# A change to a kernel

A Trainium2 kernel in raw Bass. Each change is traced through the code before it is run; then its result is given, and at the end why.

## The inputs

From the reference program:

~~~python
D_MODEL = 1024
BATCH = 1
SEQ = 256
DEPTH = 1
MEM_LEN = 256
ROPE_THETA = 500000.0
EPS = 1e-6
NEG = -1e30
Q_BLOCK = 128
N_BRANCH = 3
BRANCH_WIDTH = 512
A_HEADS = 8
A_HEAD_DIM = 64
A_ROT = A_HEAD_DIM // 4
IDX_HEADS = 8
IDX_DIM = 64
IDX_ROT = IDX_DIM // 4
TOPK_MAX = 256
B_HEADS = 8
B_NOPE = 64
B_ROPE = 32
B_VDIM = 64
B_QK = B_NOPE + B_ROPE
B_Q_RANK = 384
B_KV_RANK = 256
M_HEADS = 4
M_HEAD_DIM = 128
SPLITS = (
    A_HEADS * A_HEAD_DIM,
    A_HEADS * A_HEAD_DIM,
    A_HEADS * A_HEAD_DIM,
    IDX_HEADS * IDX_DIM,
    IDX_DIM,
    IDX_HEADS,
    BRANCH_WIDTH,
    B_Q_RANK,
    B_KV_RANK,
    B_ROPE,
    BRANCH_WIDTH,
    M_HEADS * M_HEAD_DIM,
    BRANCH_WIDTH,
    N_BRANCH * D_MODEL,
)
D_IN = (4 * A_HEADS * A_HEAD_DIM + IDX_DIM + IDX_HEADS + BRANCH_WIDTH
        + B_Q_RANK + B_KV_RANK + B_ROPE + BRANCH_WIDTH
        + M_HEADS * M_HEAD_DIM + BRANCH_WIDTH + N_BRANCH * D_MODEL)
CHUNK = 64
DA_HEADS = 4
DA_QK_DIM = D_MODEL // 16
def setup_inputs(seed=0):
    out = dict(first_inputs(seed))
    for name, value in second_inputs(seed + 1).items():
        if name != "x":
            out[name + "_2"] = value
    return out
def setup_inputs(seed=0):
    import zlib
    import numpy as np
    out = dict(_drawn_inputs(seed))
    spreads = {}
    factors = {'g_qn_a': 4.446,
     'g_kn_a': 7.616,
     'g_cq': 5.809,
     'g_ckv': 5.054,
     'g_qn_b': 5.232,
     'g_kn_b': 5.168,
     'g_mem': 8.0,
     'g_qn_m': 6.777,
     'g_kn_m': 7.871,
     'da_out_norm_2': 2.77,
     'norm_cross_2': 8.0,
     'norm_mem_2': 4.029,
     'cross_q_norm_2': 8.0,
     'cross_k_norm_2': 5.317,
     'b_group_2': 28.64,
     'b_expert_2': 29.377,
     'gla_out_norm_2': 4.15,
     'norm_ffn_2': 8.0}
    for name, (base, spread) in spreads.items():
        noise = np.random.default_rng([zlib.crc32(name.encode()), seed]).standard_normal(out[name].shape)
        drawn = base * np.exp(spread * noise) if base else spread * noise
        out[name] = __import__('jax').numpy.asarray(drawn.astype(out[name].dtype))
    for name, factor in factors.items():
        out[name] = (out[name] * factor).astype(out[name].dtype)
    return out
~~~

## The kernel

This version passes the check below. Parts that the changes do not touch are left out, as marked.

~~~python
import math
from contextlib import ExitStack
import numpy as np
import concourse.bass as bass
from concourse import mybir
F32 = mybir.dt.float32
I32 = mybir.dt.int32
BF16 = mybir.dt.bfloat16
U32 = mybir.dt.uint32
ALU = mybir.AluOpType
ACT = mybir.ActivationFunctionType
AX_X = mybir.AxisListType.X
P = 128
D = 1024
S = 256
TT = S // P
KD = D // P
# ... lines 18 to 27 left out
GROUP = 4
# ... lines 29 to 36 left out
PJ_QA, PJ_KA, PJ_VA, PJ_QI, PJ_KI, PJ_WI, PJ_CKV, PJ_KR, PJ_CQ, PJ_QM, PJ_W = 0, 512, 1024, 1536, 2048, 2112, 2120, 2376, 2408, 2792, 3304
GC_NORM, GC_MEM, GC_MIX, GC_CROSS, GC_MEM2, GC_CQ, GC_CKV, GC_GATEB, GC_FFN, GC_N = 0, 8, 16, 24, 32, 40, 43, 45, 47, 55
GB_A, GB_B, GB_M, GB_DA, GB_DAO, GB_GLAO, GB_X, GB_ROUTE, GB_LAM, GB_N = 0, 128, 320, 576, 704, 832, 960, 1472, 1508, 1764
def two_block_layer(nc, A, out):
    ctx = ExitStack()
    with ctx:
        def sb(name, cols, dt=F32, parts=P):
            return ctx.enter_context(nc.sbuf_tensor(name, [parts, cols], dt))
        def sem(name):
            return ctx.enter_context(nc.semaphore(name))
        ring = sb("ring", RING * SLOT)
        PJ = sb("PJ", 2 * SLOT)
        BIG1 = sb("BIG1", 3072 + 1024 + TT * D)
        ZT = BIG1[:, 0:3072]
# ... lines 51 to 56 left out
        XT = BIG2[:, 3328:5376]
# ... lines 58 to 60 left out
        R5 = sb("R5", 4096)
        SQE = sb("SQE", SLOT)
        ident = sb("ident", P)
        MASKS = sb("MASKS", S + 3 * P)
        causal, past, future, ones = MASKS[:, 0:S], MASKS[:, S:S + P], MASKS[:, S + P:S + 2 * P], MASKS[:, S + 2 * P:]
        before = sb("before", P, BF16)
# ... lines 67 to 81 left out
        SME = SQE[:, 2048:4096]
        SM, EX = SME[:, 0:1024], SME[:, 1024:2048]
# ... lines 84 to 88 left out
        RS = sb("RS", 32)
# ... lines 90 to 94 left out
        def kt(ap, k):
            return ap.rearrange("p (k s) -> p k s", k=k)
        X3, R1v, R3v = v2(X), v2(R1), v2(R3)
        ZTv = v2(ZT)
        XT3, R2T = kt(XT[:, :], KD), kt(R2[:, :], KD)
        PJ3 = PJ[:, 0:TT * PJ_W].rearrange("p (t n) -> p t n", t=TT)
        QB = R4[:, :].rearrange("p (t n) -> p t n", t=TT)
        KB = R2[:, 0:1536].rearrange("p (t h d) -> p t h d", t=TT, h=8)
        KNB = R3[:, 0:1024].rearrange("p (t h d) -> p t h d", t=TT, h=8)
# ... lines 104 to 110 stand in the diff
        QMT, KMT = kt(R5[:, 0:1024], 4), kt(R5[:, 1024:2048], 4)
        IX3, SEL3 = v2(IX, S), v2(SEL, S)
        DQ, DK, DV, GV, GG = (PJ[:, i * 1024:(i + 1) * 1024].rearrange("p (t n) -> p t n", t=TT) for i in range(5))
        KNZ, KPZ, QLZ = (kt(ZT[:, i * 1024:(i + 1) * 1024], 4) for i in range(3))
        QP, QN, KE = (kt(PJ[:, 5120 + i * 512:5632 + i * 512], 2) for i in range(3))
        KEN = PJ[:, 6656:7680].rearrange("p (c n d) -> p c n d", c=2, n=4)
        ATT = R5[:, 3072:4096].rearrange("p (t h q) -> p t h q", t=TT, h=4)
# ... lines 118 to 152 left out
        block_chunks = ["mv", "qi", "qm"] + gate_chunks + ["wout0", "wout1", "ckv0", "dq", "dk", "gv", "ckv1", "gg"]
        WS = slots[RING - 1]
        S_a, S_b = (WS[:, 1024 * i:1024 + 1024 * i].rearrange("p (k n) -> p k n", k=4) for i in range(2))
        T_x, T_mem2 = (t.rearrange("p (i k q) -> p i k q", i=4, k=4) for t in (WS[:, 2048:4096], R5[:, 2048:4096]))
        def quarters(T3):
            return [[T3[:, 4 * i:4 * i + 4, j * P:(j + 1) * P] for j in range(2)] for i in range(2)]
# ... lines 159 to 165 stand in the diff
        small_landed = sem("small_landed")
        pos_landed = sem("pos_landed")
# ... lines 168 to 189 left out
        pads_cleared = sem("pads_cleared")
# ... lines 191 to 317 left out
        def wait_full(eng, key):
            if key in acc_no:
                n = acc_no[key]
                eng.wait_ge(acc_full[n % 2], n // 2 + 1)
                return ACC[n % 2]
            b, n = aux_no[key]
            eng.wait_ge(aux_full[b], n + 1)
            return AUX[b]
        def wait_drained(eng, key):
            if key in acc_no:
                n = acc_no[key]
                eng.wait_ge(acc_free[n % 2], n // 2 + 1)
            else:
                b, n = aux_no[key]
                eng.wait_ge(aux_free[b], n + 1)
        def free_sem(key):
            return acc_free[acc_no[key] % 2] if key in acc_no else aux_free[aux_no[key][0]]
        units = {
# ... lines 336 to 342 left out
        first_unit, n_units = {}, 0
# ... lines 344 to 346 left out
        def keys_of(t):
            return P if t == 0 else S
        def buf(T, u):
            return T[:, (u % 2) * 512:(u % 2) * 512 + 512]
# ... lines 351 to 405 left out
        def _(pe):
# ... lines 407 to 413 left out
            def aux(b, key):
                n = aux_uses[b]
                aux_uses[b] += 1
                aux_no[key] = (b, n)
                if n:
                    pe.wait_ge(aux_free[b], n)
                return AUX[b], aux_full[b]
# ... lines 421 to 423 left out
            def project(name, lhs, k=KD, a=0, width=512, key=None, between=None, after=None, ready=None):
                if name == "mk":
                    pe.wait_ge(first_landed, 16)
                else:
                    wait_chunk(name)
                bank, full = acc(key or name)
                w = slot_of(name)
                for t in range(TT):
                    if t and between:
                        between()
                    for i in range(k):
                        if (name, t, i) == ("mk", 0, 4):
                            wait_chunk(name)
                        if ready and t == 0:
                            ready(i)
                        mm = nc.tensor.matmul(bank[:, t * 512:t * 512 + width], lhs[:, i, t * P:(t + 1) * P],
                                              w[:, i, a:a + width], start=(i == 0), stop=(i == k - 1))
                        if (t, i) == (TT - 1, k - 1):
                            mm.then_inc(full, 1)
                        if after:
                            after(t * k + i + 1, TT * k)
                last_job[name] = key or name
            def project_t(name, rhs, tiles=4, m=P, after=None, k=KD, a=0, key=None):
                wait_chunk(name)
                bank, full = acc(key or name)
                w = slot_of(name)
                for j in range(tiles):
                    for i in range(k):
                        mm = nc.tensor.matmul(bank[0:m, j * S:(j + 1) * S], w[:, i, a + j * P:a + j * P + m],
                                              rhs[:, i, :], start=(i == 0), stop=(i == k - 1))
                        if (j, i) == (tiles - 1, k - 1):
                            mm.then_inc(full, 1)
# ... lines 456 to 458 left out
            def project_rows(names, lhs, key, before=lambda t, h: None, by_half=False, order=range(KD), ready=lambda i: None):
                for t in range(TT):
                    for h in range(2):
                        before(t, h)
                        if by_half:
                            bank, full = acc((key, t, h))
                        elif h == 0:
                            bank, full = acc((key, t))
# ... lines 467 to 474 left out
                        if by_half or h:
                            mm.then_inc(full, 1)
                for h in range(2):
                    last_job[names[h]] = (key, TT - 1, h) if by_half else (key, TT - 1)
            def turn(b, key):
                bank, full = aux(b, key)
                for j, src in enumerate(jobs[key]):
                    mm = nc.tensor.transpose(bank[0:src.shape[1], j * P:(j + 1) * P], src, ident[:, :])
                mm.then_inc(full, 1)
# ... lines 484 to 487 left out
                        turn(spread * t + g, (name, t, g))
            def wait_turned(name, tiles=range(TT)):
# ... lines 490 to 500 stand in the diff
                        bank, full = aux(SB0 + u % 2, ("S", u))
                        for i in range(2):
                            mm = score(bank[:, i * nk:(i + 1) * nk], t, h, i, nk)
                        mm.then_inc(full, 1)
                    if 2 <= s < U + 2:
                        u = first_unit[name] + s - 2
                        t, h = units[name][s - 2]
                        nk = keys_of(t)
                        pe.wait_ge(normed, u + 1)
                        bank, full = aux(TB, ("T", u))
# ... lines 511 to 516 left out
                        mm.then_inc(full, 1)
                    if s >= 3:
# ... lines 519 to 522 left out
                        bank, full = aux(OB, ("O", u))
# ... lines 524 to 539 left out
                        mm.then_inc(full, 1)
# ... lines 541 to 577 left out
            def spread(name, a, b, begin=0, ready=()):
                at = [a]
                def after(done, total):
# ... lines 581 to 584 left out
                    while at[0] < upto:
                        attend(name, at[0], at[0] + 1)
                        at[0] += 1
                return after
            def plain_score(queries, keys):
                return lambda o, t, h, i, nk: nc.tensor.matmul(o, queries(t, h, i), keys(h, i, nk), start=True, stop=True)
            def cross_score(o, t, h, i, nk):
# ... lines 592 to 607 stand in the diff
            pe.wait_ge(mem_landed, 16)
            for t, g in ((0, 0), (0, 1), (1, 0)):
                turn(2 * t + g, ("mem", t, g))
            pe.wait_ge(gains_landed, 16 * len(gains))
            bank, full = aux(3, "gains")
            nc.tensor.transpose(bank[:, 0:GC_N], GR[:, :], ident[0:GC_N, 0:GC_N]).then_inc(full, 1)
# ... lines 614 to 634 left out
            project("ukv", CKVT, k=2, a=512, width=512, key="ukv1")
            pe.wait_ge(roped, 1)
            for t in range(TT):
                turn(t, ("qi", t))
                turn(2 + t, ("ki", t))
            project("qa", XT3)
# ... lines 641 to 655 stand in the diff
            for t in range(TT):
                turn(t, ("qa", t))
                turn(2 + t, ("ka", t))
            tiles = [(name, t) for t in range(TT) for name in ("qa", "ka")]
            project_t("zb", XT3, after=spread("A", 0, 11, begin=7, ready=tiles + ["va"]))
            project_blocks("qm", XT3, T_x, x0_sums)
# ... lines 662 to 686 left out
            wait_drained(pe, ("O", first_unit["A"] + 7))
            for h in range(2):
                project_t("wb0", YT[:, 0:4, :], k=4, a=512 * h, key=f"wb0{h}")
            for n in (1, 2):
                project_blocks(f"gate{n}0", XT3, T_x, x0_sums, turned=True)
                project_blocks(f"gate{n}1", XT3, T_x, x0_sums, turned=True)
                wait_drained(pe, ("O", first_unit["ABM"[n]] + len(units["ABM"[n]]) - 1))
# ... lines 694 to 701 left out
            project_blocks("wout0", R1T, T_x, merged_sums, after=lambda done: pe.wait_ge(merged_ready, 2) if done == 4 else None)
# ... lines 703 to 709 left out
            bank, full = acc("gate_z")
# ... lines 711 to 713 left out
            mm.then_inc(full, 1)
# ... lines 715 to 721 left out
            bank, full = aux(3, "kend")
            for t in range(TT):
                for h in range(2):
                    mm = nc.tensor.transpose(bank[:, (2 * t + h) * P:(2 * t + h + 1) * P], KE[:, h, t * P:(t + 1) * P],
                                             ident[:, :])
# ... lines 727 to 739 stand in the diff
                turn(2 + t, ("dk", t))
            def make_states():
                wait_drained(pe, "kend")
                wait_drained(pe, "gv")
                for c in range(3):
                    bank, full = aux(c, ("state", c))
# ... lines 746 to 748 left out
                    mm.then_inc(full, 1)
            def finish_gla():
                wait_drained(pe, ("intra", 1))
                wait_drained(pe, ("state", 2))
                for t in range(TT):
                    bank, full = aux(2 + t, ("gla", t))
# ... lines 755 to 764 left out
                    mm.then_inc(full, 1)
            project("dv", XT3, between=finish_gla, after=lambda done, total: make_states() if done == 4 else None)
            for t in range(TT):
                wait_drained(pe, ("dq", t))
# ... lines 769 to 823 left out
            def score_experts(t):
                bank, full = aux(3, ("router", t))
# ... lines 826 to 830 left out
                mm.then_inc(full, 1)
            def count_before(t):
                pe.wait_ge(route_ready, t + 1)
                bank, full = aux(3, ("ranks", t))
# ... lines 835 to 899 left out
            bank, full = aux(3, "totals")
# ... lines 901 to 995 left out
        def _(sp):
# ... lines 997 to 1001 left out
            for c, (name, width, parts) in enumerate(chunks):
                if slot_before[c]:
                    wait_full(sp, last_job[slot_before[c]])
                for first, src in parts:
                    k, n = src.shape[1], src.shape[2]
                    dst = slot_of(name)[:, 0:k, first:first + n]
                    if c == 0:
                        sp.dma_start(dst[:, 0:4, :], src[:, 0:4, :]).then_inc(first_landed, 16)
                        dst, src = dst[:, 4:KD, :], src[:, 4:KD, :]
# ... lines 1011 to 1016 left out
                if name == "wout0":
                    wait_full(sp, "gate21")
                    sp.dma_start(v2(XT), rows(A["mem_2"])).then_inc(mem2_landed, 16)
            wait_full(sp, ("mix", 1, 1))
            wait_full(sp, ("mix", 1, 0))
            for name, a, b in (("w_group_2", 32, 36), ("w_expert_2", 0, 32)):
                sp.dma_start(kt(WR, KD)[:, :, a:b], A[name][0].rearrange("(k p) n -> p k n", p=P)).then_inc(router_landed, 16)
            for g in range(GROUPS):
                for kind in range(3):
                    for e in range(GROUP):
# ... lines 1027 to 1036 left out
                        elif n == 5:
                            wait_full(sp, ("S", first_unit["C"] + 3))
                            wait_full(sp, ("T", first_unit["C"] + 3))
# ... lines 1040 to 1065 left out
            with sp.If(fullest > CAP):
                sp.wait_ge(moe_down[1], GROUPS)
                for w, dst, landed in ((WG, all_gates[0], 0), (WU, all_gates[1], 1), (WD, all_down, 2)):
                    sp.dma_start(dst, w[0].rearrange("(p k) n -> p k n", p=P)).then_inc(all_landed[landed], 16)
# ... lines 1070 to 1081 left out
        def _(pool):
            steps = [0]
            def link(ins):
                steps[0] += 1
                ins.then_inc(pool_steps, 1)
                pool.wait_ge(pool_steps, steps[0])
# ... lines 1088 to 1104 left out
            g.affine_select(out=past[:, :], in_=past[:, :], compare_op=ALU.is_ge, fill=0.0, base=0,
                            pattern=[[1, P]], channel_multiplier=-1)
            g.affine_select(out=future[:, :], in_=future[:, :], compare_op=ALU.is_gt, fill=0.0, base=0,
                            pattern=[[-1, P]], channel_multiplier=1)
            link(g.affine_select(out=before[:, :], in_=before[:, :], compare_op=ALU.is_gt, fill=0.0, base=0,
                                 pattern=[[1, P]], channel_multiplier=-1))
# ... lines 1111 to 1117 stand in the diff
                       .unsqueeze(1).unsqueeze(1).broadcast_to([P, groups, 2, half]) for c in (160, 128)]
                n = groups * 2 * half
                xc, xs = (ROT[:, i * 256:i * 256 + n].rearrange("p (g a d) -> p g a d", g=groups, a=2) for i in range(2))
# ... lines 1121 to 1159 left out
            wait_drained(pool, "qi")
# ... lines 1161 to 1179 left out
            for t in range(TT):
                rope(heads(PJ3, t, PJ_QA, 16, 64), t, 0, 8, 2, 16)
            g.memset(SMALL[:, 73:74], 0.0).then_inc(roped, 1)
            for name in ["qm"] + gate_chunks[0:3]:
# ... lines 1184 to 1190 stand in the diff
                weight_sums(name)
            wait_full(pool, ("x1", 1, 1))
            wait_full(pool, ("x1", 1, 0))
            g.memset(ZT[:, :], 0.0).then_inc(pads_cleared, 1)
            g.memset(KEN, 0.0).then_inc(pads_cleared, 1)
            for name in ("dq", "dk"):
# ... lines 1197 to 1202 left out
            g.tensor_tensor(KE, kt(GK, 2), kt(EE, 2), ALU.mult).then_inc(gla_products, 1)
# ... lines 1204 to 1213 left out
        def _(act):
            a_ = nc.scalar
            steps = [0]
            def link(ins):
                steps[0] += 1
                ins.then_inc(act_steps, 1)
                act.wait_ge(act_steps, steps[0])
# ... lines 1221 to 1228 left out
            def square_heads(src, dst, w):
# ... lines 1230 to 1232 left out
                a_.activation(dst, src, ACT.Square, scale=w ** -0.5).then_inc(squares_ready, 1)
            def drain(key, pairs):
                bank = wait_full(act, key)
                for dst, src in pairs:
                    last = a_.activation(dst, src(bank), ACT.Copy)
                last.then_inc(free_sem(key), 1)
            def by_token(T3, c, width=512):
                return [(T3[:, t, c:c + width], lambda b, t=t: b[:, t * 512:t * 512 + width]) for t in range(TT)]
            def drain_turned(key, dst, n, rows_=P):
# ... lines 1242 to 1252 stand in the diff
                    if s < U:
                        u = first_unit[name] + s
                        nk = keys_of(units[name][s][0])
# ... lines 1256 to 1261 left out
                    if s >= 2:
# ... lines 1263 to 1268 left out
                        a_.activation(buf(PT, u)[:, 0:n], bank[:, 0:n], ACT.Copy).then_inc(free_sem(("T", u)), 1)
# ... lines 1270 to 1274 left out
            a_.activation(trig[:, 128:192], trig[:, 64:128], ACT.Sin).then_inc(trig_ready, 1)
            def drain_mem(key, c):
# ... lines 1277 to 1280 left out
                last.then_inc(free_sem(key), 1)
# ... lines 1282 to 1288 left out
            drain("cq", by_token(PJ3, PJ_CQ, 384))
            drain("small", by_token(PJ3, PJ_KI, 360))
# ... lines 1291 to 1299 left out
            drain("uq0", by_token(QB, 0))
            drain("uq1", by_token(QB, 512, 256))
            wait_drained(act, "uq1")
            square_heads(QB, SQ[:, 0:1536].rearrange("p (t n) -> p t n", t=TT), 96)
            for g in range(2):
# ... lines 1305 to 1323 stand in the diff
            square_heads(PJ3[:, :, 0:1024], SQ[:, :].rearrange("p (t n) -> p t n", t=TT), 64)
            drain("va", by_token(PJ3, PJ_VA))
            def tanh_of(key, dst, cols_=lambda b: b[:, :], done=None):
                bank = wait_full(act, key)
# ... lines 1328 to 1334 stand in the diff
            wait_drained(act, "qm")
            square_heads(PJ3[:, :, PJ_QM:PJ_QM + 512], SQ[:, 0:1024].rearrange("p (t n) -> p t n", t=TT), 128)
            for t in range(TT):
                for h in range(2):
                    drain_turned(("qb", t, h), QBT[:, 4 * h:4 * h + 4, :], 4, 96)
                    drain_turned(("kb", t, h), KBT[:, 4 * h:4 * h + 4, :], 4, 96)
            soften("B")
            tanh_of("zm", ZT[:, 2048:3072])
            for t in range(TT):
                drain_turned(("qm", t), QMT, 4)
                drain_turned(("km", t), KMT, 4)
            def tanh_gate(c):
                wait_drained(act, gate_chunks[c])
                a_.activation(TH[c % 2], TH[c % 2], ACT.Tanh, scale=0.5).then_inc(gate_tanh, 1)
# ... lines 1349 to 1358 left out
            def drain_mem2(key, T3, c):
# ... lines 1360 to 1363 left out
                last.then_inc(free_sem(key), 1)
# ... lines 1365 to 1371 left out
            drain("gr", [(GRT[:, :], lambda b: b[0:16, 0:S])])
            bank = wait_full(act, "gqk")
            a_.activation(GQ, bank[:, 0:512], ACT.Copy, scale=64 ** -0.5)
            a_.activation(GK, bank[:, 512:1024], ACT.Copy).then_inc(free_sem("gqk"), 1)
# ... lines 1376 to 1379 left out
            last.then_inc(free_sem("gate_z"), 1)
# ... lines 1381 to 1383 left out
            a_.activation(LA, LA, ACT.Ln, bias=1.0).then_inc(decay_a, 1)
# ... lines 1385 to 1388 left out
            a_.activation(EL, LSUM, ACT.Exp).then_inc(decay_e, 1)
            wait_drained(act, "dk")
            wait_drained(act, "dq")
            square_heads(PJ[:, 0:2048], SQ[:, :], 64)
            scale_mem2("ckv1", R1v, 512)
            act.wait_ge(gla_products, 1)
# ... lines 1395 to 1403 stand in the diff
            act.wait_ge(heads_normed, 6)
            for t in range(TT):
                drain(("gla", t), [(OG[:, t, :], lambda b: b[:, :])])
# ... lines 1407 to 1409 left out
            drain("dv", by_token(DV, 0))
# ... lines 1411 to 1415 left out
            for k in range(2):
                wait_drained(act, ("O", first_unit["C"] - 1 - k))
            square_heads(MIXA, SQ[:, 0:1024].rearrange("p (t n) -> p t n", t=TT), 128)
            for h in (1, 0):
                for t in range(TT):
                    drain_turned(("mix", t, h), XT3[:, 4 * h:4 * h + 4, :], 4)
# ... lines 1422 to 1426 left out
            for t in range(TT):
                for h in range(2):
# ... lines 1429 to 1431 left out
                    drain(key, [(CQN[:, t, h * 512:(h + 1) * 512], lambda b: b[:, 0:512])])
                    if (t, h) == (1, 0):
                        for k in range(TT):
                            for g in range(2):
                                drain_turned(("xk", k, g), CK8[:, 4 * g:4 * g + 4, :], 4)
                        for g in range(2):
                            drain_turned(("xq", 0, g), CQ8[:, 4 * g:4 * g + 4, :], 4)
            for g in range(2):
                drain_turned(("xq", 1, g), CQ8[:, 4 * g:4 * g + 4, :], 4)
# ... lines 1441 to 1451 left out
            for h in range(2):
                drain_turned(("x3", 0, h), X3T[:, 4 * h:4 * h + 4, :], 4)
            square_x3(1, 0)
            scale_rows(0)
            drain_turned(("x3", 1, 0), X3T[:, 0:4, :], 4)
            square_x3(1, 1)
            drain_turned(("x3", 1, 1), X3T[:, 4:8, :], 4)
            scale_rows(1)
            act.wait_ge(route_exp, 1)
            a_.activation(R_exp, R_dif, ACT.Exp).then_inc(route_exp, 1)
# ... lines 1462 to 1466 left out
            for g in range(GROUPS):
                act.wait_ge(moe_gate, g + 1)
                a_.activation(M_gated, AUX[2][:, :], ACT.Tanh, scale=0.5).then_inc(moe_tanh, 1)
# ... lines 1470 to 1473 left out
                a_.activation(M_place, AUX[3][:, 0:256], ACT.Copy).then_inc(moe_picks_t, 1)
# ... lines 1475 to 1477 left out
                for h in range(2 if g < GROUPS - 1 else 1):
                    act.wait_ge(moe_down[h], g + 1)
                    a_.activation(M_o[:, h * 512:(h + 1) * 512], AUX[2 + h][:, :], ACT.Copy).then_inc(moe_out[h], 1)
                load_after(g, 2)
            with act.If(fullest > CAP):
                with act.Fori(0, N_EXPERTS * TT) as u:
                    act.wait_ge(all_gate, u + 1)
                    a_.activation(M_gated, AUX[0][:, :], ACT.Tanh, scale=0.5).then_inc(all_tanh, 1)
# ... lines 1486 to 1493 left out
        def _(dve):
            v = nc.vector
            steps = [0]
            def link(ins):
                steps[0] += 1
                ins.then_inc(dve_steps, 1)
                dve.wait_ge(dve_steps, steps[0])
            def rsqrt(n, src, out=None):
# ... lines 1502 to 1509 left out
                for k in range(3):
# ... lines 1511 to 1515 left out
                    dst = y if k < 2 else RS[:, 0:n] if out is None else out
# ... lines 1517 to 1520 left out
            def norm_rows(n, src, dst, squared, col=64):
                dve.wait_ge(rows_squared, squared)
                rsqrt(2, SMALL[:, col:col + 2])
                for t in range(TT):
                    v.tensor_scalar(dst[:, t, :], src[:, t, :], RS[:, t:t + 1], None, ALU.mult).then_inc(rows_normed, 1)
            def norm_tile(t, src, dst, squared):
                dve.wait_ge(rows_squared, squared)
                rsqrt(1, SMALL[:, 64 + t:65 + t])
                v.tensor_scalar(dst[:, t, :], src[:, t, :], RS[:, 0:1], None, ALU.mult).then_inc(rows_normed, 1)
            def drain_rows(name, dst, gain, tiles=range(TT), table=GC):
                for t in tiles:
                    for h in range(2):
                        key = (name, t, h)
                        bank = wait_full(dve, key)
                        v.tensor_tensor(dst[:, 4 * h:4 * h + 4, t * P:(t + 1) * P],
                                        bank[:, :].rearrange("p (k q) -> p k q", k=4),
                                        table[:, gain + 4 * h:gain + 4 * h + 4].unsqueeze(2).broadcast_to([P, 4, P]),
                                        ALU.mult).then_inc(free_sem(key), 1)
# ... lines 1539 to 1550 left out
            def gain_heads(view, c, factor=None):
                h, w = view.shape[1], view.shape[2]
                gb = GB[:, c:c + w].unsqueeze(1).broadcast_to([P, h, w])
                if factor is None:
                    return v.tensor_tensor(view, view, gb, ALU.mult)
                return v.scalar_tensor_tensor(out=view, in0=view, scalar=factor, in1=gb, op0=ALU.mult, op1=ALU.mult)
            def hv(ap, h):
                return ap.rearrange("p (h w) -> p h w", h=h)
# ... lines 1559 to 1568 stand in the diff
                    ins = v.tensor_scalar(m, b, scales[name], None, ALU.mult)
                else:
                    ins = v.scalar_tensor_tensor(out=m, in0=b, scalar=scales[name],
                                                 in1=mask.unsqueeze(1).broadcast_to([P, 2, nk]), op0=ALU.mult, op1=ALU.add)
                ins.then_inc(free_sem(("S", u)), 1)
                wait_drained(dve, ("S", u))
                v.tensor_reduce(stat(u, 0), m, AX_X, ALU.max, negate=True).then_inc(masked, 1)
            def normalize(name, u, t, h):
# ... lines 1577 to 1585 left out
                else:
                    v.tensor_tensor(e, e, stat(u, 2).unsqueeze(2).broadcast_to([P, 2, nk]), ALU.mult).then_inc(normed, 1)
            def take_output(name, u, t, h):
                bank = wait_full(dve, ("O", u))
                free = free_sem(("O", u))
# ... lines 1591 to 1602 left out
            def attention(name, a=0, b=None):
                U = len(units[name])
# ... lines 1605 to 1608 left out
            def combine(name, outs, parts=range(4)):
# ... lines 1610 to 1617 left out
                for part in parts:
# ... lines 1619 to 1626 left out
                    elif part == 2:
                        link(v.tensor_tensor(o22, m7, o21, ALU.add))
                        v.tensor_tensor(o21, o22, m4, ALU.subtract)
                        v.tensor_tensor(o22, m5, o22, ALU.add).then_inc(free_sem((name, "low")), 1)
                    else:
                        wait_full(dve, name)
                        v.tensor_tensor(o12, m3, o12, ALU.add).then_inc(free_sem(name), 1)
# ... lines 1634 to 1647 left out
            def silu_t(key, dst):
# ... lines 1649 to 1651 left out
                v.scalar_tensor_tensor(out=dst, in0=dst, scalar=1.0, in1=bank[:, :], op0=ALU.add,
                                       op1=ALU.mult).then_inc(free_sem(key), 1)
            dve.wait_ge(consts_ready, 1)
            bank = wait_full(dve, "gains")
            v.tensor_copy(GC[:, :], bank[:, 0:GC_N]).then_inc(free_sem("gains"), 1)
# ... lines 1657 to 1680 left out
            drain_rows("x0", XT3, GC_NORM)
# ... lines 1682 to 1699 left out
            for t in range(TT):
                for name, n, dst, gain in (("cq", 3, CQT, GC_CQ), ("ckv", 2, CKVT, GC_CKV)):
                    bank = wait_full(dve, (name, t))
                    v.tensor_tensor(dst[:, :, t * P:(t + 1) * P], bank[:, 0:n * P].rearrange("p (k q) -> p k q", k=n),
                                    GC[:, gain:gain + n].unsqueeze(2).broadcast_to([P, n, P]),
                                    ALU.mult).then_inc(free_sem((name, t)), 1)
            combine("qi", by_rows(PJ3, PJ_QI), range(3, 4))
            link(v.tensor_scalar(WI, PJ3[:, :, PJ_WI:PJ_WI + 8], 64 ** -0.5 * 8 ** -0.5, None, ALU.mult))
            def apply_heads(per_tile, gain, count=True):
                for t in range(TT):
                    view, c = per_tile(t)
                    ins = scale_heads(view, c, view.shape[1])
                link(ins)
                for t in range(TT):
                    view, c = per_tile(t)
                    ins = gain_heads(view, gain)
                ins.then_inc(heads_normed, 1)
            norm_heads(SQ[:, 0:1536], 16, 96, lambda: apply_heads(lambda t: (hv(QB[:, t, :], 8), 8 * t), GB_B), 1)
            norm_heads(SQ[:, 0:1536], 16, 96, lambda: apply_heads(lambda t: (KB[:, t, :, :], 8 * t), GB_B + 96), 1)
# ... lines 1719 to 1726 stand in the diff
                    if h == 0:
                        ins = v.tensor_scalar(acc_, r, WI[:, t, h:h + 1], None, ALU.mult)
# ... lines 1729 to 1785 left out
            for n in range(3):
# ... lines 1787 to 1789 left out
                for h in range(2):
                    dst = R1[:, h * 1024:(h + 1) * 1024]
# ... lines 1792 to 1797 left out
                    ins.then_inc(free_sem(key), 1)
# ... lines 1799 to 1818 left out
            drain_rows("x1", XT3, GC_MIX)
# ... lines 1820 to 1829 left out
            for c in range(8):
                one = slice(64 * c, 64 * c + 64)
# ... lines 1832 to 1834 left out
            ls = chunked_(LSUM)
            v.tensor_tensor(chunked_(LC), ls, ls[:, :, 31:32].broadcast_to([P, 8, CHUNK]), ALU.subtract)
# ... lines 1837 to 1843 stand in the diff
                    r = slice(64 * i, 64 * i + 64)
                    ins = v.tensor_tensor(dst.rearrange("p (h i) q -> p h i q", i=2)[r, :, i, :], kt(a, 2)[r], kt(b, 2)[r],
# ... lines 1846 to 1860 left out
            link(v.memset(ATT, 0.0))
            bank = wait_full(dve, "kend")
            kb_ = bank[:, :].rearrange("p (n d) -> p n d", n=4)
            v.tensor_copy(KEN[0:64, 0, :, :], kb_[0:64])
# ... lines 1865 to 1873 stand in the diff
                for h in range(2):
                    for i in range(2):
                        r = slice(64 * i, 64 * i + 64)
# ... lines 1877 to 1882 left out
                ins.then_inc(free_sem(("state", c)), 1)
# ... lines 1884 to 1915 left out
            def add_tile(key, t):
                bank = wait_full(dve, (key, t))
                v.tensor_tensor(X3[:, t, :], bank[:, :], X3[:, t, :], ALU.add).then_inc(free_sem((key, t)), 1)
                wait_drained(dve, (key, t))
            for t in range(TT):
                add_tile("wo", t)
                norm_tile(t, X3, ZTv, 6 + t)
                drain_rows("x2", XT3, GC_CROSS, [t])
# ... lines 1924 to 1939 left out
            def route(t):
                bank = wait_full(dve, ("router", t))
                v.scalar_tensor_tensor(out=R_log[:, t, 0:36], in0=bank[:, 0:36], scalar=R_rs[:, t:t + 1],
                                       in1=GB[:, GB_ROUTE:GB_ROUTE + 36], op0=ALU.mult,
                                       op1=ALU.add).then_inc(free_sem(("router", t)), 1)
# ... lines 1945 to 1954 left out
            def rank(t):
                dve.wait_ge(route_ready, t + 1)
                bank = wait_full(dve, ("ranks", t))
                v.scalar_tensor_tensor(out=R_rank[:, t, :], in0=bank[:, 0:32], scalar=1.0, in1=SELH[:, t, :], op0=ALU.add,
                                       op1=ALU.mult).then_inc(free_sem(("ranks", t)), 1)
# ... lines 1960 to 2002 left out
            for g in range(GROUPS):
# ... lines 2004 to 2007 left out
                for t in range(TT):
                    view = M_gpick[:, t, :].rearrange("p (e c) -> p e c", e=GROUP)
# ... lines 2010 to 2074 left out
~~~

## The check

Each version is built for the chip and then run in the instruction-level simulator with its race detector on. The run must end, and the outputs must be finite and agree with the reference within bounds. A version can fail by a data race, a semaphore race, a deadlock, NaN or inf, wrong values, a read of memory that it has not written, or a refusal by the build. The simulator fills memory that was never written with NaN and refuses most reads of bytes that still belong to an earlier tile.

## Change 1, to the kernel above

~~~diff
--- before.py
+++ after.py
@@ -104,7 +104,7 @@
         VB = R3[:, 1024:2048].rearrange("p (t h d) -> p t h d", t=TT, h=8)
         CQT, CKVT = kt(R2[:, 0:768], 3), kt(R2[:, 768:1280], 2)
         YT = kt(ZT[:, :], 12)
-        QPAD = kt(R5[:, 0:2048], 8)
+        QT4 = kt(R5[:, 0:1024], 4)
         KT4 = kt(R5[:, 2048:3072], 4)
         KIT = R5[:, 2048:2304]
         QBT, KBT = kt(R5[:, 0:2048], 8), kt(R5[:, 2048:4096], 8)
@@ -159,7 +159,8 @@
         spare = [R5[:, :], SQE[:, :], BIG2[:, 1280:5376], BIG1[:, 2048:6144]]
         OUT = v2(PJ)
         ACC = [ctx.enter_context(nc.psum_tensor(f"ACC{i}", [P, 1024], F32)) for i in range(2)]
-        AUX = [ctx.enter_context(nc.psum_tensor(f"AUX{i}", [P, 512], F32)) for i in range(4)]
+        PAIR = [ctx.enter_context(nc.psum_tensor(f"PAIR{i}", [P, 1024], F32)) for i in range(2)]
+        AUX = [PAIR[i // 2][:, i % 2 * 512:i % 2 * 512 + 512] for i in range(4)]
         SB0, TB, OB = 0, 2, 3
         slot_landed = [sem(f"slot_landed{i}") for i in range(RING)]
         gains_landed = sem("gains_landed")
@@ -490,11 +491,24 @@
                 for t in tiles:
                     for g in range(2):
                         wait_drained(pe, (name, t, g))
+            def score_both(u, h):
+                full = [aux(SB0 + i, ("S", u + i))[1] for i in range(2)]
+                for t in range(TT):
+                    nk = keys_of(t)
+                    for i in range(2):
+                        r = slice(64 * i, 64 * i + 64)
+                        mm = nc.tensor.matmul(AUX[SB0 + i][:, t * P:t * P + nk], QT4[r, h, t * P:(t + 1) * P],
+                                              KT4[r, h, 0:nk], start=True, stop=True)
+                        if t == TT - 1:
+                            mm.then_inc(full[i], 1)
             def attend(name, a=0, b=None):
                 score, value, dims = branches[name]
                 U = len(units[name])
                 for s in range(a, U + 3 if b is None else b):
-                    if s < U:
+                    if s < U and name in ("A", "DA"):
+                        if s % TT == 0:
+                            score_both(first_unit[name] + s, units[name][s][1])
+                    elif s < U:
                         u = first_unit[name] + s
                         t, h = units[name][s]
                         nk = keys_of(t)
@@ -592,16 +606,14 @@
                 nc.tensor.matmul(o, CQ8[:, 2 * h, i * P:(i + 1) * P], CK8[:, 2 * h, :], start=True, stop=False)
                 return nc.tensor.matmul(o, CQ8[:, 2 * h + 1, i * P:(i + 1) * P], CK8[:, 2 * h + 1, :],
                                         start=False, stop=True)
-            padded_score = plain_score(lambda t, h, i: QPAD[:, 2 * h + i, t * P:(t + 1) * P],
-                                       lambda h, i, nk: KT4[:, h, 0:nk])
             branches = {
-                "A": (padded_score, lambda j, h, d: PJ3[:, j, PJ_VA + P * h:PJ_VA + P * h + P], 1),
+                "A": (None, lambda j, h, d: PJ3[:, j, PJ_VA + P * h:PJ_VA + P * h + P], 1),
                 "B": (plain_score(lambda t, h, i: QBT[0:96, 2 * h + i, t * P:(t + 1) * P],
                                   lambda h, i, nk: KBT[0:96, 2 * h + i, 0:nk]),
                       lambda j, h, d: R3[:, 1024 + 512 * j + P * h:1024 + 512 * j + P * h + P], 1),
                 "M": (plain_score(lambda t, h, i: QMT[:, h, i * P:(i + 1) * P], lambda h, i, nk: KMT[:, h, :]),
                       lambda j, h, d: VM[:, j, P * h:P * h + P], 1),
-                "DA": (padded_score, lambda j, h, d: DV[:, j, P * h:P * h + P], 1),
+                "DA": (None, lambda j, h, d: DV[:, j, P * h:P * h + P], 1),
                 "C": (cross_score, lambda j, h, d: R3v[:, j, 256 * h + P * d:256 * h + P * d + P], 2),
             }
             pe.wait_ge(consts_ready, 1)
@@ -641,15 +653,15 @@
             for t in range(TT):
                 wait_drained(pe, ("qi", t))
                 wait_drained(pe, ("ki", t))
-            for n in range(8):
+            def dots(n):
                 t, h = n // 4, n % 4
                 nk = keys_of(t)
-                bank, full = aux(n % 4, ("dots", n))
+                full = [aux(2 * (n % 2) + i, ("dots", n, i))[1] for i in range(2)]
                 for i in range(2):
-                    mm = nc.tensor.matmul(bank[:, i * nk:(i + 1) * nk], QPAD[:, 2 * h + i, t * P:(t + 1) * P],
-                                          KIT[:, 0:nk], start=True, stop=True)
-                mm.then_inc(full, 1)
-            project("ka", XT3)
+                    r = slice(64 * i, 64 * i + 64)
+                    nc.tensor.matmul(AUX[2 * (n % 2) + i][:, 0:nk], QT4[r, h, t * P:(t + 1) * P], KIT[r, 0:nk],
+                                     start=True, stop=True).then_inc(full[i], 1)
+            project("ka", XT3, after=lambda done, total: dots(done // 2 - 1) if done % 2 == 0 else None)
             project("va", XT3)
             project_t("za", XT3)
             pe.wait_ge(roped, 3)
@@ -727,13 +739,15 @@
             mm.then_inc(full, 1)
             for t in range(TT):
                 bank, full = acc(("intra", t))
-                for h in range(4):
-                    nc.tensor.matmul(bank[:, h * P:(h + 1) * P], KNZ[:, h, t * P:(t + 1) * P],
-                                     QP[:, h // 2, t * P:(t + 1) * P], start=True, stop=True)
-                for h in range(4):
-                    mm = nc.tensor.matmul(bank[:, 512 + h * P:512 + (h + 1) * P], KPZ[:, h, t * P:(t + 1) * P],
-                                          QN[:, h // 2, t * P:(t + 1) * P], start=True, stop=True)
-                mm.then_inc(full, 1)
+                for hh in range(2):
+                    for T3, q_, a in ((KNZ, QP, 0), (KPZ, QN, 256)):
+                        for i in range(2):
+                            r = slice(64 * i, 64 * i + 64)
+                            c = 512 * i + a + hh * P
+                            mm = nc.tensor.matmul(bank[:, c:c + P], T3[r, 2 * hh + i, t * P:(t + 1) * P],
+                                                  q_[r, hh, t * P:(t + 1) * P], start=True, stop=True)
+                            if (hh, a, i) == (1, 256, 1):
+                                mm.then_inc(full, 1)
             pe.wait_ge(heads_normed, 6)
             for t in range(TT):
                 turn(t, ("dq", t))
@@ -1111,7 +1125,6 @@
             link(g.memset(past[0:64, 64:128], 0.0))
             g.memset(future[64:128, 0:64], 0.0).then_inc(consts_ready, 1)
             pool.wait_ge(consts_ready, 1)
-            g.memset(QPAD, 0.0).then_inc(pads_cleared, 1)
             def rope(view, t, off, half, step, groups):
                 x = view[:, :, off:off + 2 * half].rearrange("p g (a d) -> p g a d", a=2)
                 tab = [trig[:, c + 16 * t:c + 16 * t + 16].rearrange("p (d s) -> p d s", s=step)[:, :, 0]
@@ -1184,7 +1197,6 @@
                 weight_sums(name)
             for k in range(2):
                 wait_full(pool, ("O", first_unit["M"] + 2 + k))
-            g.memset(QPAD, 0.0).then_inc(pads_cleared, 1)
             link(g.memset(causal[:, 128:256], 0.0))
             g.memset(causal[0:64, 192:256], NEG).then_inc(pads_cleared, 1)
             for name in gate_chunks[3:6] + ["wout0", "wout1", "ckv0"]:
@@ -1242,11 +1254,6 @@
                 t = key[1]
                 drain(key, [(dst[0:rows_, :, t * P:(t + 1) * P],
                              lambda b: b[0:rows_, 0:n * P].rearrange("p (k q) -> p k q", k=n))])
-            def drain_padded(key, dst):
-                t = key[1]
-                view = dst.rearrange("p (h i) q -> p h i q", i=2)
-                drain(key, [(view[64 * i:64 * i + 64, :, i, t * P:(t + 1) * P],
-                             lambda b, i=i: b[64 * i:64 * i + 64, :].rearrange("p (k q) -> p k q", k=4)) for i in range(2)])
             def soften(name, a=0, b=None):
                 U = len(units[name])
                 for s in range(a, U + 2 if b is None else b):
@@ -1305,19 +1312,20 @@
                 drain(f"ukv{g}", [(T[:, t, 4 * g:4 * g + 4, :],
                                    lambda b, t=t, a=a: b[:, t * 512:(t + 1) * 512].rearrange("p (h a d) -> p h a d", h=4, a=2)[:, :, a, :])
                                   for t in range(TT) for a, T in enumerate((KNB, VB))])
-            act.wait_ge(pads_cleared, 1)
-            for t in range(TT):
-                drain_padded(("qi", t), QPAD)
+            for t in range(TT):
+                drain_turned(("qi", t), QT4, 4)
                 drain(("ki", t), [(KIT[:, t * P:(t + 1) * P], lambda b: b[:, 0:P])])
             act.wait_ge(kb_joined, 1)
             square_heads(R2[:, 0:1536], SQ[:, 0:1536], 96)
             drain("qa", by_token(PJ3, PJ_QA))
             for n in range(8):
                 nk = keys_of(n // 4)
-                bank = wait_full(act, ("dots", n))
                 if n >= 2:
                     act.wait_ge(relu_used, n - 1)
-                a_.activation(buf(SM, n)[:, 0:2 * nk], bank[:, 0:2 * nk], ACT.Relu).then_inc(free_sem(("dots", n)), 1)
+                for i in range(2):
+                    bank = wait_full(act, ("dots", n, i))
+                    a_.activation(buf(SM, n)[:, i * nk:(i + 1) * nk], bank[:, 0:nk], ACT.Relu).then_inc(
+                        free_sem(("dots", n, i)), 1)
             drain("ka", by_token(PJ3, PJ_KA))
             wait_drained(act, "ka")
             wait_drained(act, "qa")
@@ -1328,7 +1336,7 @@
                 a_.activation(dst, cols_(bank), ACT.Tanh, scale=0.5).then_inc(done or tanh_ready, 1)
             tanh_of("za", ZT[:, 0:1024])
             for t in range(TT):
-                drain_padded(("qa", t), QPAD)
+                drain_turned(("qa", t), QT4, 4)
                 drain_turned(("ka", t), KT4, 4)
             soften("A")
             tanh_of("zb", ZT[:, 1024:2048])
@@ -1395,9 +1403,9 @@
             act.wait_ge(gla_padded, 1)
             wait_drained(act, "gg")
             a_.activation(R3[:, 0:1024], GG.rearrange("p t n -> p (t n)"), ACT.Tanh, scale=0.5).then_inc(tanh_ready, 1)
-            act.wait_ge(pads_cleared, 5)
-            for t in range(TT):
-                drain_padded(("dq", t), QPAD)
+            act.wait_ge(pads_cleared, 3)
+            for t in range(TT):
+                drain_turned(("dq", t), QT4, 4)
                 drain_turned(("dk", t), KT4, 4)
             act.wait_ge(lambda_dots, 1)
             a_.activation(SMALL[:, 50:52], SMALL[:, 48:50], ACT.Exp).then_inc(lambda_exp, 1)
@@ -1559,10 +1567,14 @@
             def mask_scores(name, u, t, h):
                 nk = keys_of(t)
                 bank = wait_full(dve, ("S", u))
+                b = bank[:, 0:2 * nk].rearrange("p (i k) -> p i k", i=2)
+                if name in ("A", "DA"):
+                    if t == 0:
+                        wait_full(dve, ("S", u + 1))
+                    b = PAIR[SB0 // 2][:, :].rearrange("p (i k) -> p i k", i=2)[:, :, t * P:t * P + nk]
                 if u >= 4:
                     wait_full(dve, ("T", u - 4))
                 m = blocks(u, nk)
-                b = bank[:, 0:2 * nk].rearrange("p (i k) -> p i k", i=2)
                 mask = {"A": None if t is None else SEL3[:, t or 0, 0:nk], "B": causal[:, S - nk:S],
                         "DA": causal[:, S - nk:S]}.get(name)
                 if mask is None:
@@ -1719,8 +1731,8 @@
             for n in range(8):
                 t = n // 4
                 nk = keys_of(t)
-                wait_drained(dve, ("dots", n))
                 for i in range(2):
+                    wait_drained(dve, ("dots", n, i))
                     h = 2 * (n % 4) + i
                     r = buf(SM, n)[:, i * nk:(i + 1) * nk]
                     acc_ = IX3[:, t, 0:nk]
@@ -1837,7 +1849,7 @@
             v.tensor_tensor(chunked_(LE), ls[:, :, 63:64].broadcast_to([P, 8, CHUNK]), ls, ALU.subtract).then_inc(decay_a, 1)
             combine("dk", by_rows(DK))
             dve.wait_ge(decay_e, 1)
-            dve.wait_ge(pads_cleared, 4)
+            dve.wait_ge(pads_cleared, 2)
             link(v.tensor_copy(DEC, chunked_(EL)[:, :, 63]))
             for dst, a, b in ((KNZ, GK, EN), (KPZ, GK, EP), (QLZ, GQ, EL)):
                 for i in range(2):
@@ -1865,9 +1877,10 @@
             v.tensor_copy(KEN[64:128, 1, :, :], kb_[64:128]).then_inc(free_sem("kend"), 1)
             for t in range(TT):
                 bank = wait_full(dve, ("intra", t))
-                pb = bank[:, :].rearrange("p (a h q) -> p a h q", a=2, h=4)
-                link(v.copy_predicated(ATT[:, t, :, :], past[:, :].bitcast(U32).unsqueeze(1).broadcast_to([P, 4, P]), pb[:, 0]))
-                v.copy_predicated(ATT[:, t, :, :], future[:, :].bitcast(U32).unsqueeze(1).broadcast_to([P, 4, P]),
+                pb = bank[:, :].rearrange("p (i a h q) -> p a i h q", i=2, a=2, h=2)
+                at = ATT[:, t, :, :].rearrange("p (h i) q -> p i h q", i=2)
+                link(v.copy_predicated(at, past[:, :].bitcast(U32).unsqueeze(1).unsqueeze(1).broadcast_to([P, 2, 2, P]), pb[:, 0]))
+                v.copy_predicated(at, future[:, :].bitcast(U32).unsqueeze(1).unsqueeze(1).broadcast_to([P, 2, 2, P]),
                                   pb[:, 1]).then_inc(free_sem(("intra", t)), 1)
             for c in range(3):
                 bank = wait_full(dve, ("state", c))
~~~

### Trace

1. The hunks in order.
 - `QPAD` (R5 columns 0:2048, 8 blocks) becomes `QT4` (R5 0:1024, 4 blocks).
 - Four one-bank `AUX` tensors become halves of two two-bank `PAIR` tensors.
 - `score_both` is added, and `attend` calls it for A and DA on even steps. It touches AUX0, AUX1 and the `("S", u)` keys.
 - `padded_score` goes; the A and DA branches carry None.
 - `dots` uses two banks per n with keys `("dots", n, i)`, issued inside `project("ka")`.
 - Intra matmuls become 64-row ones, with a new column layout in ACC.
 - Both QPAD memsets on Pool go, with two `pads_cleared` increments.
 - `drain_padded` becomes `drain_turned`, and the ACT dots drain is split by i.
 - `pads_cleared` waits go from 1 to none, 5 to 3, and 4 to 2.
 - `mask_scores` reads across a PAIR. The DVE dots wait is per i. `copy_predicated` takes 4-dim views.

2. PSUM space and banks. ACC is 2 x 4 KiB and PAIR is 2 x 4 KiB, in all 16 KiB, as before. `PAIR[i // 2][:, i % 2 * 512:...]` gives AUX0 and AUX1 the halves of PAIR0. Each half is 2 KiB, and every tensor before it is a whole number of banks. AUX items are now access patterns; the printed uses slice or rearrange them, as is done with `ZT`. This closes for the printed lines.

3. Do the half-height operands hold the right heads? The old drain put partitions `64*i:64*i+64` of block h into head 2h+i. `drain_turned(..., QT4, 4)` puts block h whole in `QT4[:, h]`, so `QT4[r, h]` with r = 64i:64i+64 is head 2h+i. The dropped partitions met only zeros. `KT4[r, h]` starts on the same partitions. For the dots, the old product used `KIT[:, 0:nk]` with head 2h+1 nonzero only in partitions 64:128, so the KI columns already had to be in both halves. `KIT[r, 0:nk]` is therefore valid. Starts 0 and 64 with 64 partitions are legal row positions.

4. Can two row tiles meet in one bank? The Trainium skill's PSUM page says that writes from different row tiles into one bank × quadrant collide. `score_both` sends i=0 to AUX0 and i=1 to AUX1. `dots` sends i to AUX[2*(n%2)+i]. Intra uses `c = 512 * i + a + hh * P`, so i picks the bank. For i=0, columns are 0, 128, 256, 384; for i=1, 512 to 896. No bank takes both row tiles of a group, and each reuse goes through a free wait.

5. Columns in `score_both`: t=0 writes 0:128 and t=1 writes 128:384, within 512. Each matmul has start and stop, with nothing accumulating over another. The DVE view is `PAIR[0]` as (i k), sliced `t*P:t*P+nk`, shape [P,2,nk], equal to `blocks(u, nk)`. One instruction reads two banks, which trn2 allows.

6. Are the reads ordered after the writes? `full[0]` and `full[1]` are incremented on the t=1 matmuls. At t=0 DVE waits for `("S", u)` and `("S", u + 1)`, so all four matmuls are finished. At t=1 the earlier wait still covers bank 0. The intra group has one increment on (hh, a, i) = (1, 256, 1); the TensorE page states that matmuls complete in program order, so it covers both banks.

7. Is bank 0 freed too early? DVE's mask for t=0 frees AUX0, yet the t=1 mask still reads it. The next `score_both` builds `full` first, so both `aux_free[0]` and `aux_free[1]` are waited on before any matmul. The increment on AUX1 comes from the t=1 mask, the last reader. For pair (2,3), mask 1 must therefore be finished. A different later user of AUX0 would wait only for the early increment. For A, `spread("A", 0, 11)` runs through step 10, and step 9 waits `normed` for unit 7, after mask 7. Nothing else printed takes AUX0 between those steps. DA's attend calls are left out, but its mix turns need the outputs, and ACT waits on the O keys first. No racing line is printed.

8. Does scoring two units ahead deadlock? At PE step 4 the pair (4,5) needs mask 3. In general step s needs mask(s-1), which waits `("T", s-5)`, issued at step s-3. Could DVE sit in `take_output(j)` before mask(s-1)? O(j) needs T(j) drained, which in `soften` comes at ACT step j+2 after the exp of unit j+2, hence after mask j+2. In the passing order DVE must then do mask j+2 before `take_output(j)`, so j is at most s-4, and O(s-4) is issued at PE step s-1. No cycle. At the last even step, 6, mask 5 is needed; the same count holds.

9. Unit order. `score_both` needs units u and u+1 to be (0,h) and (1,h). The unit table (lines 336 to 342) is left out. `s % TT == 0` fits head-major order; nothing printed contradicts it. The readiness list holds both tiles of qa and ka plus va, and the visible waits for dq run over both t; how `spread` consumes the list is left out.

10. `dots` inside `project("ka")`. `done` runs 1 to 16, and even values give dots 0 to 7. Dots 0 follows matmul 2 and dots 7 follows the one that increments full. The ka bank is in ACC, so its open group is not cleared. Dots 2 needs AUX0 and AUX1 freed by dots 0. ACT reaches the dots after draining qa, issued before ka. `acc("ka")` needs ukv1 drained, which ACT does before qi. DVE reaches its loop on qi, QB and KB work, not ka. After the loop ACT drains ka. No cycle.

11. SM halves. ACT waits `relu_used >= n-1` before either half of buf(SM, n), covering use n-2; relu_used's increment is left out. DVE waits `("dots", n, i)` before reading half i, which is `i*nk:(i+1)*nk`, as ACT wrote. QT4 and KIT are rewritten by qa and ka drains only after ACT waited for every dots full. Closed.

12. Removed memsets. New `pads_cleared` increments: causal 1, ZT 2, KEN 3. Old 4 was ZT, now 2; old 5 was KEN, now 3. The wait of 1 guarded only QPAD zeros, and QT4 is fully written by both t drains before reading. For the second use, the ACT write follows the full of the dq turns, issued after M's scores on PE in order, so QMT's reads are finished. Any further waits on this semaphore in left-out lines cannot be judged.

13. Intra drain. 1024 splits as i=2, a=2, h=2, q=128, and `pb[:, 0]` is [P, i, h, q] from columns 512i+128h, matching c for a=0; a=1 adds 256. `at` maps ATT head 2h+i to (i, h). The masks broadcast to [P,2,2,P]. Three free dims fit the 3-D patterns as the rope views do. PE computes KNZ head 2hh+i with `q_[r, hh]`, and the zero rows of KNZ dropped nothing. The `link` between the predicated copies stays.

14. Weighing. No certain fault was found. The riskiest access is the t=1 mask's read of AUX0 after AUX0 was already released; the two `aux` waits before the first matmul of the next `score_both` close it within a branch, and `normed` closes it at A's end. What remains open includes the hidden unit order and DA's hidden neighbours. The forecast is a pass.

Verdict before the run: it passes the check (chance of passing: 80 in 100).

### Result

The version passed the check. It also gave the right result on a Trainium2 chip.

## Why change 1 passed

A near version failed with a data race:

~~~text
PsumBankConflict: PSUM bank conflict (core 0): PE WRITE(ACC0) and the earlier PE WRITE(ACC0) both use PSUM bank 0, partitions 0-31, and nothing orders them: the earlier instruction is PE instruction #1324 and engine PE is only synchronized with PE instructions through #1315. PSUM collision: two Tensor Engine matmuls from different row tiles (stationary operands at SBUF partitions 0 and 64, tiling mode 64x128) write the same PSUM bank quadrant (partitions 0-127 and 0-127) without ordering. The PE array runs different row tiles of one tiling mode concurrently; on trn2 this is NRT error 1004 (PSUM_COLLISION) at 4 or more fp32 columns per matmul and silently wrong sums at 1-2 columns.
[cut]
~~~

From that version to this one:

~~~diff
--- before.py
+++ after.py
@@ -740,12 +740,13 @@
             for t in range(TT):
                 bank, full = acc(("intra", t))
-                for h in range(4):
-                    i, o = h % 2, h ^ 1
-                    r, ro = slice(64 * i, 64 * i + 64), slice(64 - 64 * i, 128 - 64 * i)
-                    nc.tensor.matmul(bank[:, h * P:(h + 1) * P], KNZ[r, h, t * P:(t + 1) * P],
-                                     QP[r, h // 2, t * P:(t + 1) * P], start=True, stop=True)
-                    mm = nc.tensor.matmul(bank[:, 512 + o * P:512 + (o + 1) * P], KPZ[ro, o, t * P:(t + 1) * P],
-                                          QN[ro, h // 2, t * P:(t + 1) * P], start=True, stop=True)
-                mm.then_inc(full, 1)
+                for hh in range(2):
+                    for T3, q_, a in ((KNZ, QP, 0), (KPZ, QN, 256)):
+                        for i in range(2):
+                            r = slice(64 * i, 64 * i + 64)
+                            c = 512 * i + a + hh * P
+                            mm = nc.tensor.matmul(bank[:, c:c + P], T3[r, 2 * hh + i, t * P:(t + 1) * P],
+                                                  q_[r, hh, t * P:(t + 1) * P], start=True, stop=True)
+                            if (hh, a, i) == (1, 256, 1):
+                                mm.then_inc(full, 1)
             pe.wait_ge(heads_normed, 6)
             for t in range(TT):
@@ -1877,7 +1878,8 @@
             for t in range(TT):
                 bank = wait_full(dve, ("intra", t))
-                pb = bank[:, :].rearrange("p (a h q) -> p a h q", a=2, h=4)
-                link(v.copy_predicated(ATT[:, t, :, :], past[:, :].bitcast(U32).unsqueeze(1).broadcast_to([P, 4, P]), pb[:, 0]))
-                v.copy_predicated(ATT[:, t, :, :], future[:, :].bitcast(U32).unsqueeze(1).broadcast_to([P, 4, P]),
+                pb = bank[:, :].rearrange("p (i a h q) -> p a i h q", i=2, a=2, h=2)
+                at = ATT[:, t, :, :].rearrange("p (h i) q -> p i h q", i=2)
+                link(v.copy_predicated(at, past[:, :].bitcast(U32).unsqueeze(1).unsqueeze(1).broadcast_to([P, 2, 2, P]), pb[:, 0]))
+                v.copy_predicated(at, future[:, :].bitcast(U32).unsqueeze(1).unsqueeze(1).broadcast_to([P, 2, 2, P]),
                                   pb[:, 1]).then_inc(free_sem(("intra", t)), 1)
             for c in range(3):
~~~

Replacing the zero-padded 128-row matmuls of the A and DA scores, the dots and the intra group by 64-row ones puts the two heads of a pair on different row tiles, stationary operands at partitions 0 and 64. The PSUM skill page says that two TensorE writes from different row tiles into one bank × quadrant collide, and that software must keep them apart. The place most easily broken is the intra group, where one ACC tensor takes four heads and two products.

Here `c = 512 * i + a + hh * P` lets i alone pick the bank: i=0 fills columns 0 to 511, i=1 fills 512 to 1023. `score_both` and `dots` follow the same rule with one AUX bank per i, and the `PAIR` view lets one DVE instruction read both.

The near version wrote `bank[:, h * P:(h + 1) * P]` from rows `r`, so h=0 (partition 0) and h=1 (partition 64) both landed in the first bank of ACC. The second product, `bank[:, 512 + o * P:...]` from rows `ro`, mixed row tiles in the other bank likewise. The message names two PE writes to ACC0, bank 0, with stationary operands at partitions 0 and 64 and nothing ordering them. It does not name the two matmuls; likely they are the KNZ products of h=0 and h=1. The new DVE views `pb` and `at` only follow the moved columns.

The trace in hindsight. The forecast was right. Step 4 decided it: it names the row-tile rule and checks all three groups, and its columns recount correctly (0, 128, 256, 384 against 512 to 896). Step 8's count holds too: with eight units the last `score_both` of A comes at step 6, and its use of AUX1 waits for mask 5. The pass settles the doubts on unit order in step 9, on DA's neighbours in step 7 and on further `pads_cleared` waits in step 12, all of which rested on left-out lines.

To carry over. When matmuls over 128 rows are replaced by 64-row matmuls on different row tiles, check for each PSUM bank that concurrent writes to it come from one row tile only, and that every reader's view follows the moved columns.
